# A change to a kernel

A Trainium2 kernel in Tile for eight cores. Each change is traced through the code before it is run; then its result is given, and at the end why.

## The inputs

From the reference program:

~~~python
D_MODEL = 2048
BATCH = 1
SEQ = 256
DEPTH = 1
DA_HEADS = 8
DA_HEAD_DIM = 64
DA_V_DIM = 2 * DA_HEAD_DIM
NSA_HEADS = 16
NSA_KV_GROUPS = 4
NSA_HEADS_PER_GROUP = NSA_HEADS // NSA_KV_GROUPS
NSA_HEAD_DIM = 64
CMP_BLOCK = 32
CMP_STRIDE = 16
CMP_HIDDEN = 256
SLC_BLOCK = 64
SLC_TOPK = 16
N_LOCAL_BLOCKS = 2
WINDOW = 512
Q_BLOCK = 128
REL_BUCKETS = 32
REL_MAX_DIST = 128
REL_HEADS = DA_HEADS + NSA_HEADS
PEER_HEADS = 8
PEER_NKEYS = 128
PEER_EXPERTS = PEER_NKEYS * PEER_NKEYS
PEER_KEY_DIM = 128
PEER_TOPK = 16
PEER_CHUNK = 128
DN_ALPHA = (2 * DEPTH) ** 0.25
DN_BETA = (8 * DEPTH) ** -0.25
LN_EPS = 1e-5
NEG = -1e30
FORCE_SCORE = 1e4
DA_QK_W = DA_HEADS * 2 * DA_HEAD_DIM
DA_V_W = DA_HEADS * DA_V_DIM
NSA_Q_W = NSA_HEADS * NSA_HEAD_DIM
NSA_KV_W = NSA_KV_GROUPS * NSA_HEAD_DIM
NSA_GATE_W = 3 * NSA_HEADS
IN_SIZES = (DA_QK_W, DA_QK_W, DA_V_W, NSA_Q_W, NSA_KV_W, NSA_KV_W, NSA_KV_W, NSA_KV_W, NSA_KV_W, NSA_KV_W, NSA_GATE_W, D_MODEL, D_MODEL)
~~~

The reference program's inputs, by name, type and shape, before any split over the cores:

~~~text
x: bfloat16 [1, 256, 2048]
w_in: bfloat16 [1, 2048, 9776]
da_lam_q: bfloat16 [1, 2, 64]
da_lam_k: bfloat16 [1, 2, 64]
da_subln_g: bfloat16 [1, 128]
cmp_pe_k: bfloat16 [1, 32, 64]
cmp_w1_k: bfloat16 [1, 2048, 256]
cmp_w2_k: bfloat16 [1, 256, 64]
cmp_pe_v: bfloat16 [1, 32, 64]
cmp_w1_v: bfloat16 [1, 2048, 256]
cmp_w2_v: bfloat16 [1, 256, 64]
w_branch_da: bfloat16 [1, 1024, 2048]
w_branch_nsa: bfloat16 [1, 1024, 2048]
w_out: bfloat16 [1, 2048, 2048]
ln1_g: bfloat16 [1, 2048]
ln1_b: bfloat16 [1, 2048]
peer_wq: bfloat16 [1, 2048, 1024]
peer_subkey1: bfloat16 [1, 128, 64]
peer_subkey2: bfloat16 [1, 128, 64]
peer_u: bfloat16 [1, 16384, 2048]
peer_v: bfloat16 [1, 16384, 2048]
ln2_g: bfloat16 [1, 2048]
ln2_b: bfloat16 [1, 2048]
rel_bias: bfloat16 [32, 24]
~~~

## The kernel

This version passes the check below. Parts that the changes do not touch are left out, as marked.

~~~python
import numpy as np
import concourse.bass as bass
from concourse import mybir
BF = mybir.dt.bfloat16
F32 = mybir.dt.float32
U32 = mybir.dt.uint32
AF = mybir.ActivationFunctionType
ALU = mybir.AluOpType
AX = mybir.AxisListType
GROUPS = [list(range(8))]
AXES = ("core_a", "core_b", "hbm")
ALPHA = 2.0 ** 0.25
NEG = -1e30
EPS = 1e-5
GC = 2.0 * 0.7978845608028654
def input_shard_spec():
    return {
        "peer_u": (None, AXES, None),
        "peer_v": (None, AXES, None),
        "w_branch_da": (None, None, AXES),
        "w_branch_nsa": (None, None, AXES),
        "w_out": (None, None, AXES),
        "peer_wq": (None, None, AXES),
    }
def _buckets():
    dist = np.arange(256)
    n = dist.astype(np.float32)
    nf = np.maximum(n, np.float32(1))
    large = 16 + (
        np.log(nf / np.float32(16)) / np.float32(np.log(8.0)) * np.float32(16)
    ).astype(np.int32)
    large = np.minimum(large, 31)
    return np.where(dist < 16, dist, large)
def _consts():
# ... lines 35 to 41 left out
    for qt in range(2):
# ... lines 43 to 52 left out
    for j in range(383):
        d = 255 - j
        if d >= 0:
            m[bk[d], j] = 1.0
        else:
            m[32, j] = 1.0
    return c.astype(bf), m.astype(bf)
def kernel(tc, ins, outs):
    nc = tc.nc
    V, S, P, T, Q = nc.vector, nc.scalar, nc.gpsimd, nc.tensor, nc.sync
    pid = nc.partition_id()
    pidh = pid // 2
    cst_np, m_np = _consts()
    cst_d = nc.inline_tensor(cst_np, name="cst_tab")
    m_d = nc.inline_tensor(m_np, name="bkt_tab")
    w_in = ins["w_in"][0]
    with tc.sbuf_pool(name="keep", bufs=1) as kp, tc.sbuf_pool(name="ring", bufs=1) as rg:
        NA, NU = 10, 16
        def col(w, c0, n):
            return w[:, bass.ds(c0, n)].rearrange("(k p) c -> p k c", p=128)
        def slot(shape):
            return rg.tile(shape, BF, name="ra", bufs=NA)
        def big(shape):
            return rg.tile(shape, BF, name="big", bufs=5)
        cst = kp.tile([128, 768], BF, name="cst")
        ident = cst[:, 0:128]
        anti = cst[:, 128:256]
        iota = cst[:, 256:384]
        bk = kp.tile([33, 384], BF, name="bk")
        tab = kp.tile([33, 3], BF, name="tab")
        V.memset(tab[32:33, :], NEG)
        xT = big([128, 16, 256])
        oT = kp.tile([128, 2, 256], BF, name="oT")
        sg = kp.tile([128, 4, 256], BF, name="sg")
        ones = kp.tile([128, 1], BF, name="ones")
        V.memset(ones[:], 1.0)
        avg8 = kp.tile([8, 128], F32, name="avg8")
        V.memset(avg8[:], 1.0 / 2048.0)
        idf = kp.tile([128, 128], F32, name="idf")
        epst = kp.tile([128, 1], F32, name="epst")
        V.memset(epst[:], EPS)
        one = kp.tile([128, 1], F32, name="one")
        V.memset(one[:], 1.0)
        psum = tc.psum_pool(name="psf", bufs=1)
        pq = psum.__enter__()
        class PS:
            NB = {"acc": 2, "log": 2, "wtp": 1, "tp": 1, "ut": 2}
            def tile(self, shape, dt, name):
                return pq.tile(shape, dt, name=name, bufs=self.NB[name])
        pp = PS()
        front = tc.sbuf_pool(name="front", bufs=1)
        fp = front.__enter__()
        S.preload_act_table_set("natural_log_exp_and_others")
        ET = mybir.EngineType
        xn = [slot([128, 2048]) for _ in range(2)]
        lqk = fp.tile([128, 2, 2, 64], BF, name="lqk")
        subg = fp.tile([128, 1], BF, name="subg")
        pen = fp.tile([32, 2, 64], BF, name="pen")
        ldm = tc.manual_schedule(engines={ET.Pool, ET.SP})
        ldm.__enter__()
        warm = fp.tile([128, 512], BF, name="warm")
        V.memset(warm[:], 0.0)
        tabf = fp.tile([32, 24], BF, name="tabf")
        Q.dma_start(out=tabf[:], in_=ins["rel_bias"][:, :])
        S.dma_start(out=bk[:], in_=m_d[:, :])
        S.dma_start(out=xn[1][:], in_=ins["x"][0][128:256, :])
        Q.dma_start(out=cst[:], in_=cst_d[:, :])
        Q.dma_start(out=xn[0][:], in_=ins["x"][0][0:128, :])
        pv = nc.vector.partition_id()
        V.tensor_copy(tab[0:32, 0:1], tabf[:, bass.ds(pv, 1)])
        V.tensor_copy(tab[0:32, 1:3], tabf[:, bass.ds(pv * 2 + 8, 2)])
        bps = pp.tile([3, 384], F32, name="acc")
        T.matmul(bps[:], lhsT=tab[:], rhs=bk[:], start=True, stop=True)
        bsb = fp.tile([3, 384], BF, name="bsb")
        V.tensor_copy(bsb[:], bps[:])
        def keep_warm(ps, n):
            for _ in range(n):
                T.matmul(ps, lhsT=warm[:, 0:ps.shape[0]], rhs=warm[:, 0:ps.shape[1]], start=True, stop=True)
        wps = pp.tile([128, 512], F32, name="acc")
        keep_warm(wps[:], 8)
        vecd = nc.dram_tensor("biasvec", [3, 384], BF, kind="Internal")
        Q.dma_start(out=vecd[:, :], in_=bsb[:])
        V.tensor_copy(idf[:], ident)
        trev = fp.tile([128, 3, 256], BF, name="trev")
        P.dma_start(out=pen[:, 0, :], in_=ins["cmp_pe_k"][0])
        P.dma_start(out=pen[:, 1, :], in_=ins["cmp_pe_v"][0])
        def col_load(out, c0, n):
            Q.dma_start(out=out, in_=col(w_in, c0, n))
        def wl(parts):
            t = slot([128, 16, 128])
            o = 0
            for c0, n in parts:
                col_load(t[:, :, o:o + n], c0, n)
                o += n
            return t
        def kvoff(kind):
            return pidh * 64 + (4096 + 256 * kind)
        w1 = []
        def w1_load():
            l8 = len(w1)
            t = slot([128, 8, 256])
            for i, nm in enumerate(("cmp_w1_k", "cmp_w1_v")):
                Q.dma_start(out=t[64 * i:64 * i + 64],
                            in_=ins[nm][0][l8 * 512:l8 * 512 + 512, :].rearrange("(l d) c -> d l c", d=64))
            w1.append(t)
        wqn = wl([(pid * 128 + 3072, 128)])
        Q.dma_start(out=trev[:], in_=bass.AP(vecd, 0, [[1, 128], [384, 3], [1, 256]]))
        wkk = wl([(kvoff(2), 64), (kvoff(4), 64)])
        wgs = fp.tile([128, 16, 6], BF, name="wgs")
        col_load(wgs[:], pid * 6 + 5632, 6)
        wkv = wl([(kvoff(0), 64), (kvoff(1), 64)])
        w1_load()
        w1_load()
        w1_load()
        w1_load()
        wqd = wl([(pid * 128, 128)])
        wkd = wl([(pid * 128 + 1024, 128)])
        wv = big([128, 16, 256])
        col_load(wv[:, :, 128:192], kvoff(3), 64)
        col_load(wv[:, :, 192:256], kvoff(5), 64)
        col_load(wv[:, :, 0:128], pid * 128 + 2048, 128)
        wmg = [[], []]
        wb = [None, None]
        for b in (1, 0):
            for hk in range(2):
                t = slot([128, 8, 256])
                Q.dma_start(out=t[:], in_=w_in[hk * 1024:hk * 1024 + 1024, bass.ds(pid * 256 + (5680 + 2048 * b), 256)]
                            .rearrange("(k p) c -> p k c", p=128))
                wmg[b].append(t)
        for b in (1, 0):
            nm = ("w_branch_da", "w_branch_nsa")[b]
            wb[b] = kp.tile([128, 8, 256], BF, name=nm + "_s")
            Q.dma_start(out=wb[b][:], in_=ins[nm][0].rearrange("(k p) c -> p k c", p=128))
        uns = []
        bulk = []
        def bulk_load(out, in_, after=None):
            h = out.shape[1] // 2
            for s in (slice(0, h), slice(h, 2 * h)):
                ld = Q.dma_start(out=out[:, s], in_=in_[:, s])
                if after is not None:
                    tc.add_manual_dep(ld.ins, after.ins.name, mybir.DependencyInfo(
                        mybir.DependencyClass.Sync, mybir.DependencyReason.DATA), reason="background load")
                    after = None
                if len(bulk) >= 3:
                    tc.add_manual_dep(ld.ins, bulk[-3].ins.name, mybir.DependencyInfo(
                        mybir.DependencyClass.Sync, mybir.DependencyReason.DATA), reason="background load")
                bulk.append(ld)
        def uload(n):
            for _ in range(n):
                e = len(uns)
                un = slot([128, 2048])
                bulk_load(un[:], ins["peer_u"][0][e * 128:(e + 1) * 128, :])
                uns.append(un)
        uload(3)
        wo = kp.tile([128, 16, 256], BF, name="wo")
        for hk in range(2):
            bulk_load(wo[:, hk * 8:hk * 8 + 8, :],
                      ins["w_out"][0][hk * 1024:hk * 1024 + 1024, :].rearrange("(k p) c -> p k c", p=128))
        uload(7)
        wq = kp.tile([128, 16, 128], BF, name="wq")
        w2k = fp.tile([128, 2, 64], BF, name="w2k")
        P.dma_start(out=w2k[:], in_=ins["cmp_w2_k"][0].rearrange("(k p) d -> p k d", p=128))
        w2v = fp.tile([128, 2, 64], BF, name="w2v")
# ... lines 216 to 219 left out
        sk = kp.tile([128, 2, 64], BF, name="sk")
        P.dma_start(out=sk[:, 0, :], in_=ins["peer_subkey1"][0])
        P.dma_start(out=sk[:, 1, :], in_=ins["peer_subkey2"][0])
        lno = kp.tile([128, 2, 2], BF, name="lno")
        P.dma_start(out=lno[:, 0, :], in_=ins["ln1_g"][0][bass.ds(pid * 256, 256)].rearrange("(k p) -> p k", p=128))
        P.dma_start(out=lno[:, 1, :], in_=ins["ln1_b"][0][bass.ds(pid * 256, 256)].rearrange("(k p) -> p k", p=128))
        ln2 = kp.tile([128, 2, 256], BF, name="ln2")
        for i, nm in enumerate(("ln2_g", "ln2_b")):
            P.dma_start(out=ln2[:, i, :], in_=ins[nm][0].rearrange("(q o c) -> q o c", q=8, o=1).to_broadcast([8, 16, 256]))
        subgf = fp.tile([128, 1], F32, name="subgf")
# ... lines 230 to 233 left out
        for tt in range(2):
            for g in range(2):
                tp = pp.tile([128, 8, 128], BF, name="log")
                for k in range(8):
                    kk_ = g * 8 + k
                    T.transpose(tp[:, k, :], xn[tt][:, kk_ * 128:(kk_ + 1) * 128], ident)
                if g == 0:
                    V.tensor_copy(xT[:, g * 8:g * 8 + 8, tt * 128:(tt + 1) * 128], tp[:])
                else:
                    S.copy(xT[:, g * 8:g * 8 + 8, tt * 128:(tt + 1) * 128], tp[:])
        def projT(lhs, w=0):
            ps = pp.tile([128, 256], F32, name="acc")
            keep_warm(ps[:], w)
            for k in range(16):
                T.matmul(ps[:], lhsT=lhs(k), rhs=xT[:, k, :], start=(k == 0), stop=(k == 15))
            return ps
        def diag(scal, nm):
            d = fp.tile([128, 128], BF, name=nm)
            V.tensor_scalar(out=d[:], in0=ident, scalar1=scal, scalar2=None, op0=ALU.mult)
            return d
        def softmax(ls, nm):
            mxn = fp.tile([128, 2], F32, name="mx" + nm)
            pr = fp.tile([128, 2, 256], BF, name="pr" + nm)
            sm = fp.tile([128, 2], F32, name="sm" + nm)
            for m in range(2):
                nk = ls[m].shape[-1]
                V.tensor_reduce(out=mxn[:, m:m + 1], in_=ls[m], axis=AX.X, op=ALU.max, negate=True)
                S.activation(out=pr[:, m, 0:nk], in_=ls[m], func=AF.Exp,
                             bias=mxn[:, m:m + 1], accum_out=sm[:, m:m + 1])
            return pr, sm
        def logits(nk, qs, q, k, m, tr, tag, w=0):
            lm = pp.tile([128, 256], F32, name=tag)
            keep_warm(lm[:], w)
            T.matmul(lm[:, 0:nk], lhsT=q[64 * m:64 * m + 64, qs], rhs=k[64 * m:64 * m + 64, 0:nk],
                     start=True, stop=False)
            T.matmul(lm[:, 0:nk], lhsT=anti, rhs=trev[:, tr, 256 - nk:256], start=False, stop=True)
            return lm[:, 0:nk]
        def qsl(qt):
            return slice(qt * 128, qt * 128 + 128)
        nlam = fp.tile([128, 1], F32, name="nlam")
        qd = fp.tile([128, 256], BF, name="qd")
        kd = fp.tile([128, 256], BF, name="kd")
        qnf = fp.tile([128, 256], F32, name="qnf")
        qn = fp.tile([128, 256], BF, name="qn")
        qsw = fp.tile([128, 256], BF, name="qsw")
        kk = fp.tile([128, 256], BF, name="kk")
        vn = fp.tile([128, 2, 256], BF, name="vn")
        gsg = fp.tile([128, 2, 6], F32, name="gsg")
        kB = fp.tile([128, 272], BF, name="kB")
        kA = fp.tile([128, 256], BF, name="kA")
        def proj_v(c0):
            for tt in range(2):
                ps = pp.tile([128, 512], F32, name="ut" if c0 else "acc")
                if tt == 0 and c0:
                    keep_warm(ps[:], 3)
                ps = ps[:, 0:128]
                for k in range(16):
                    T.matmul(ps, lhsT=xT[:, k, tt * 128:(tt + 1) * 128], rhs=wv[:, k, c0:c0 + 128],
                             start=(k == 0), stop=(k == 15))
                if tt == 0 and c0 == 0:
                    V.tensor_copy(vn[:, tt, c0:c0 + 128], ps)
                else:
                    S.copy(vn[:, tt, c0:c0 + 128], ps)
        def lam():
            lpr = fp.tile([128, 2, 64], F32, name="lpr")
            V.tensor_tensor(out=lpr[:], in0=lqk[:, 0], in1=lqk[:, 1], op=ALU.mult)
            lsm = fp.tile([128, 2], F32, name="lsm")
            V.tensor_reduce(out=lsm[:], in_=lpr[:], axis=AX.X, op=ALU.add)
            S.activation(out=lsm[:], in_=lsm[:], func=AF.Exp)
            V.tensor_tensor(out=nlam[:], in0=lsm[:, 1:2], in1=lsm[:, 0:1], op=ALU.subtract)
            V.tensor_scalar(out=nlam[:], in0=nlam[:], scalar1=-0.2, scalar2=None, op0=ALU.add)
        def da(qt):
            nkb = qt + 1
            nk = 128 * nkb
            qs = qsl(qt)
            pr, rs = softmax([logits(nk, qs, qd, kd, m, 0, ("log", "acc")[qt]) for m in range(2)], f"d{qt}")
            yield
            V.reciprocal(rs[:], rs[:])
            w2_ = fp.tile([128, 1], F32, name=f"w2_{qt}")
            V.tensor_tensor(out=w2_[:], in0=rs[:, 1:2], in1=nlam[:], op=ALU.mult)
            d0 = diag(rs[:, 0:1], f"d0{qt}")
            d1 = diag(w2_[:], f"d1{qt}")
            wt_ps = pp.tile([128, 2, 128], F32, name="wtp")
            for kb in range(nkb):
                T.matmul(wt_ps[:, kb, :], lhsT=pr[:, 0, kb * 128:kb * 128 + 128], rhs=d0[:], start=True, stop=False)
                T.matmul(wt_ps[:, kb, :], lhsT=pr[:, 1, kb * 128:kb * 128 + 128], rhs=d1[:], start=False, stop=True)
            wt = fp.tile([128, 2, 128], BF, name=f"wt{qt}")
            V.tensor_copy(wt[:, 0:nkb, :], wt_ps[:, 0:nkb, :])
            yield
            o_ps = pp.tile([128, 128], F32, name="tp")
            for kb in range(nkb):
                T.matmul(o_ps[:], lhsT=wt[:, kb, :], rhs=vn[:, kb, 0:128], start=(kb == 0), stop=(kb == nkb - 1))
            junk = fp.tile([128, 128], BF, name="junk")
            ssq = fp.tile([128, 1], F32, name=f"ssq{qt}")
# ... lines 328 to 330 left out
            on = fp.tile([128, 128], BF, name=f"on{qt}")
            V.tensor_scalar(out=on[:], in0=o_ps[:], scalar1=ssq[:], scalar2=0.8, op0=ALU.mult, op1=ALU.mult)
            yield
            ot_ps = pp.tile([128, 128], BF, name="wtp")
            T.transpose(ot_ps[:], on[:], ident)
            V.tensor_scalar(out=oT[:, 0, qs], in0=ot_ps[:], scalar1=subgf[:], scalar2=None, op0=ALU.mult)
            yield
        cm = {}
        def cmp():
            hp = fp.tile([16, 2, 256], F32, name="hp")
            pss = [pp.tile([16, 256], F32, name="ut") for _ in range(2)]
            for l in range(32):
                src = kA if l < 16 else kB
                for i in range(2):
                    T.matmul(pss[i][:], lhsT=src[64 * i:64 * i + 64, l:l + 241:16],
                             rhs=w1[l // 8][64 * i:64 * i + 64, l % 8, :], start=(l == 0), stop=(l == 31))
                if l % 8 == 7:
                    yield
            V.tensor_copy(hp[:, 0, :], pss[0][:])
            S.copy(hp[:, 1, :], pss[1][:])
            yield
            hpw = pp.tile([128, 512], F32, name="tp")
            keep_warm(hpw[:], 3)
            hps = hpw[:, 0:64].rearrange("p (a b) -> p a b", a=4)
            for i in range(2):
                for j in range(2):
                    T.matmul(hps[:, i * 2 + j, 0:15], lhsT=hp[:, i, j * 128:(j + 1) * 128], rhs=sel16[:, 0:15],
                             start=True, stop=True)
            hx = fp.tile([128, 4, 15], F32, name="hx")
            V.tensor_copy(hx[:], hps[:, :, 0:15])
            hu = fp.tile([128, 4, 15], F32, name="hu")
            V.tensor_tensor(out=hu[:], in0=hx[:], in1=hx[:], op=ALU.mult)
            V.tensor_scalar(out=hu[:], in0=hu[:], scalar1=0.044715, scalar2=1.0, op0=ALU.mult, op1=ALU.add)
            V.tensor_tensor(out=hu[:], in0=hu[:], in1=hx[:], op=ALU.mult)
# ... lines 365 to 369 left out
            hTk = fp.tile([128, 2, 15], F32, name="hTk")
            V.tensor_tensor(out=hTk[:], in0=hu[:, 0:2], in1=hx[:, 0:2], op=ALU.mult)
            hTv = fp.tile([128, 2, 15], BF, name="hTv")
            V.tensor_tensor(out=hTv[:], in0=hu[:, 2:4], in1=hx[:, 2:4], op=ALU.mult)
            yield
            kps = pp.tile([128, 16], F32, name="tp")
# ... lines 376 to 378 left out
            kcc = fp.tile([128, 16], F32, name="kcc")
            V.tensor_copy(kcc[:, 0:15], kps[:, 0:15])
            vps = pp.tile([15, 64], F32, name="wtp")
            for j in range(2):
                T.matmul(vps[:], lhsT=hTv[:, j, :], rhs=w2v[:, j, :], start=(j == 0), stop=(j == 1))
            vcc = fp.tile([15, 64], BF, name="vcc")
# ... lines 385 to 387 left out
            lcps = [pp.tile([128, 2, 16], F32, name="ut") for _ in range(2)]
            for qt in range(2):
                for i in range(2):
                    T.matmul(lcps[i][:, qt, 0:15], lhsT=qnf[64 * i:64 * i + 64, qsl(qt)],
                             rhs=kcc[64 * i:64 * i + 64, 0:15], start=True, stop=True)
            lcs = fp.tile([128, 2, 2, 15], F32, name="lcs")
# ... lines 394 to 396 left out
            cmx = fp.tile([128, 4], F32, name="cmx")
# ... lines 398 to 402 left out
            pcb = fp.tile([128, 4, 16], BF, name="pcb")
# ... lines 404 to 407 left out
            csm = fp.tile([128, 4], F32, name="csm")
# ... lines 409 to 415 left out
            cps = pp.tile([16, 4, 128], F32, name="wtp")
            for g in range(4):
                T.matmul(cps[0:15, g, :], lhsT=pcb[:, g, 0:15], rhs=dcs[g][:], start=True, stop=True)
            pct = fp.tile([16, 4, 128], BF, name="pct")
            S.copy(pct[0:15], cps[0:15])
            cm["p"] = pct
            yield
        pts = [fp.tile([128, 2, 2, 2, 128], BF, name=f"pt{qt}") for qt in range(2)]
        def nsa(qt, i):
            nkb = qt + 1
            nk = 128 * nkb
            pr, rs = softmax([logits(nk, qsl(qt), qn if b == i else qsw, kk, b, 1 + i, ("log", "acc")[i], 4 - 4 * min(qt + i + b, 1)) for b in range(2)], f"n{i}{qt}")
            yield
            V.reciprocal(rs[:], rs[:])
            V.tensor_tensor(out=rs[:], in0=rs[:], in1=gsg[:, qt, 3 * i + 1:3 * i + 3], op=ALU.mult)
            p_ps = pp.tile([128, 2, 2, 128], F32, name="wtp" if i == 0 else "tp")
            keep_warm(p_ps[:].rearrange("p a b c -> p (a b c)"), (4, 1)[qt] if i == 0 else 1)
            for b in range(2):
                db = diag(rs[:, b:b + 1], f"db{i}{b}")
                for kb in range(nkb):
                    T.matmul(p_ps[:, b, kb, :], lhsT=pr[:, b, kb * 128:kb * 128 + 128], rhs=db[:],
                             start=True, stop=True)
            if i == 0:
                V.tensor_copy(pts[qt][:, i, :, 0:nkb, :], p_ps[:, :, 0:nkb, :])
            else:
                S.copy(pts[qt][:, i, :, 0:nkb, :], p_ps[:, :, 0:nkb, :])
            yield
        def nsa_out(qt):
            nkb = qt + 1
            on_ps = pp.tile([128, 128], F32, name="ut")
            for i in range(2):
                oo = on_ps[64 * i:64 * i + 64, :]
                for b in range(2):
                    for kb in range(nkb):
                        T.matmul(oo, lhsT=vn[:, kb, 128 + 64 * b:192 + 64 * b], rhs=pts[qt][:, i, b, kb, :],
                                 start=(b == 0 and kb == 0), stop=False)
                T.matmul(oo, lhsT=cm["v"][:], rhs=cm["p"][0:15, 2 * qt + i, :], start=False, stop=True)
            if qt == 0:
                V.tensor_copy(oT[:, 1, qsl(qt)], on_ps[:])
            else:
                S.copy(oT[:, 1, qsl(qt)], on_ps[:])
        gps = {}
        def gate_mm(b, jt, q):
            if q == 0:
                gps[b, jt] = pp.tile([128, 256], F32, name="log")
            for k in range(4 * q, 4 * q + 4):
                T.matmul(gps[b, jt][:], lhsT=wmg[b][k // 8][:, k % 8, jt * 128:jt * 128 + 128], rhs=xT[:, k, :],
                         start=(k == 0), stop=(k == 15))
        sges = {}
        def gate_cl(b, jt):
            sges[b, jt] = fp.tile([128, 256], F32, name="sge", bufs=4)
            V.tensor_scalar(out=sges[b, jt][:], in0=gps[b, jt][:], scalar1=-80.0, scalar2=None, op0=ALU.max)
        def gate_ev(b, jt):
            sge = sges[b, jt]
            S.activation(out=sge[:], in_=sge[:], func=AF.Exp, scale=-1.0)
            S.activation(out=sge[:], in_=sge[:], func=AF.Ln, bias=one[:])
            S.activation(out=sg[:, b * 2 + jt, :], in_=sge[:], func=AF.Exp, scale=-1.0)
        def allgather(dst, src, repeat, **kw):
            with tc.collective(replica_groups=GROUPS, shared_outs=[dst], sems=1) as cc:
                (sem,) = cc.sems
                inc = cc.remote_dma_broadcast_einops(dst, src, remote_sem=sem, repeat=repeat, **kw)
                cc.wait_inc(sem, inc, acquire=[dst])
        def alltoall(dst, src, rearrange, **kw):
            with tc.collective(replica_groups=GROUPS, shared_outs=[dst], sems=1) as cc:
                (sem,) = cc.sems
                inc = cc.remote_dma_broadcast_einops(dst, src, remote_sem=sem, rearrange=rearrange, **kw)
                cc.wait_inc(sem, inc, acquire=[dst])
        sel16 = fp.tile([16, 16], F32, name="sel16")
        V.tensor_copy(sel16[:], cst[0:16, 464:480])
        w2kf = fp.tile([128, 2, 2, 64], F32, name="w2kf")
        P.tensor_copy(out=w2kf[:, :, 0, :], in_=w2k[:])
        P.tensor_copy(out=w2kf[:, :, 1, :], in_=w2k[:])
        da0, da1, cg = da(0), da(1), cmp()
        n = [[nsa(qt, i) for i in range(2)] for qt in range(2)]
        oall = big([128, 2, 8, 256])
        ps = projT(lambda k: wqn[:, k, :])
        S.activation(out=qn[:], in_=ps[:], func=AF.Copy, scale=0.125)
        V.tensor_scalar(out=qnf[:], in0=ps[:], scalar1=0.125, scalar2=None, op0=ALU.mult)
        ps = pp.tile([128, 256], F32, name="acc")
        keep_warm(ps[:], 4)
        T.matmul(ps[:], lhsT=cst[:, 512:640], rhs=qn[:], start=True, stop=True)
        V.tensor_copy(qsw[:], ps[:])
        pps = pp.tile([128, 32], BF, name="tp")
        T.transpose(pps[:], pen[:].rearrange("p a d -> p (a d)"), ident[0:32, 0:32])
        V.tensor_copy(kA[:, 240:256], pps[:, 0:16])
        V.tensor_copy(kB[:, 256:272], pps[:, 16:32])
        ps = projT(lambda k: wkk[:, k, :], 9)
        S.copy(kk[:], ps[:])
        next(n[0][0])
        ps = pp.tile([128, 2, 8], F32, name="acc")
        for tt in range(2):
            for k in range(16):
                T.matmul(ps[:, tt, 0:6], lhsT=xT[:, k, tt * 128:(tt + 1) * 128], rhs=wgs[:, k, :],
                         start=(k == 0), stop=(k == 15))
        V.tensor_scalar(out=gsg[:], in0=ps[:, :, 0:6], scalar1=-80.0, scalar2=None, op0=ALU.max)
        S.activation(out=gsg[:], in_=gsg[:], func=AF.Exp, scale=-1.0)
        V.tensor_scalar(out=gsg[:], in0=gsg[:], scalar1=1.0, scalar2=None, op0=ALU.add)
        V.reciprocal(gsg[:], gsg[:])
        next(n[0][1])
        ps = projT(lambda k: wkv[:, k, :], 6)
        V.tensor_copy(kB[:, 0:256], ps[:])
        S.copy(kA[:, 0:240], ps[:, 0:240])
        next(n[0][0])
        lam()
        next(n[1][0])
        next(cg)
        next(n[0][1])
        next(n[1][1])
        next(cg)
        next(n[1][0])
        next(cg)
        next(n[1][1])
        next(cg)
        next(cg)
        ps = projT(lambda k: wqd[:, k, :])
        V.tensor_scalar(out=qd[:], in0=ps[:], scalar1=0.125, scalar2=None, op0=ALU.mult)
        next(cg)
        ps = projT(lambda k: wkd[:, k, :])
        S.copy(kd[:], ps[:])
        next(cg)
        next(da0)
        next(cg)
        next(da1)
        next(cg)
        next(da0)
        proj_v(128)
        next(cg)
        next(da1)
        proj_v(0)
        next(cg)
        next(da0)
        nsa_out(0)
        nsa_out(1)
        next(da1)
        gate_mm(1, 0, 0)
        next(da0)
        gate_mm(1, 0, 1)
        gate_mm(1, 0, 2)
        next(da1)
        with tc.collective(replica_groups=GROUPS, shared_outs=[oall[:]], sems=2) as cc:
            inc = [cc.remote_dma_broadcast_einops(oall[:, b], oT[:, b, :], remote_sem=cc.sems[b],
                                                  repeat="R p f -> S p R f") for b in (1, 0)]
            for b in (1, 0):
                cc.wait_inc(cc.sems[b], inc[1 - b], acquire=[oall[:, b]])
        gate_mm(1, 0, 3)
        gate_cl(1, 0)
        gate_ev(1, 0)
        for q in range(4):
            gate_mm(1, 1, q)
        gate_cl(1, 1)
        gate_ev(1, 1)
        for q in range(4):
            gate_mm(0, 0, q)
        gate_cl(0, 0)
        gate_ev(0, 0)
        bps2 = [pp.tile([128, 2, 256], F32, name="acc") for _ in range(2)]
        def branch(jt, b):
            for c in range(8):
                T.matmul(bps2[jt][:, b, :], lhsT=wb[b][:, c, jt * 128:jt * 128 + 128], rhs=oall[:, b, c, :],
                         start=(c == 0), stop=(c == 7))
        for q in range(4):
            gate_mm(0, 1, q)
        gate_cl(0, 1)
        gate_ev(0, 1)
        branch(0, 1)
        branch(1, 1)
        front.__exit__(None, None, None)
        mid = tc.sbuf_pool(name="mid", bufs=1, reuse_waits="tile")
        mp = mid.__enter__()
        uload(4)
        bulk_load(wq[:], ins["peer_wq"][0].rearrange("(k p) c -> p k c", p=128))
        uload(2)
        def f2():
            return mp.tile([128, 2, 256], F32, name="f2", bufs=4)
        uTs = []
        def ut(n, both=True, names=("ut",)):
            for _ in range(n):
                e, g = len(uTs) // 2, len(uTs) % 2
                if g == 0:
                    uT = rg.tile([128, 16, 128], BF, name="uT", bufs=NU)
                else:
                    uT = uTs[-1]
                tp = pp.tile([128, 8, 128], BF, name=names[len(uTs) % len(names)])
                for k in range(8):
                    T.transpose(tp[:, k, :], uns[e][:, (g * 8 + k) * 128:(g * 8 + k + 1) * 128], ident)
                if both and g == 0:
                    V.tensor_copy(uT[:, 0:8, :], tp[:])
                else:
                    S.copy(uT[:, g * 8:g * 8 + 8, :], tp[:])
                uTs.append(uT)
        mx = mp.tile([128, 2, 256], BF, name="mx")
        mall = big([128, 8, 2, 256])
        t0 = mp.tile([128, 2, 256], F32, name="t0")
        for jt in range(2):
            V.tensor_tensor(out=t0[:, jt, :], in0=bps2[jt][:, 1, :], in1=sg[:, 2 + jt, :], op=ALU.mult)
        for jt in range(2):
            branch(jt, 0)
            t1 = mp.tile([128, 256], F32, name="t1")
            V.tensor_tensor(out=t1[:], in0=bps2[jt][:, 0, :], in1=sg[:, jt, :], op=ALU.mult)
            V.tensor_tensor(out=mx[:, jt, :], in0=t0[:, jt, :], in1=t1[:], op=ALU.add)
        with tc.collective(replica_groups=GROUPS, shared_outs=[mall[:]], sems=2) as cc:
            inc = [cc.remote_dma_broadcast_einops(mall[:, :, b, :], mx[:, b, :], remote_sem=cc.sems[b],
# ... lines 618 to 620 left out
        lnof = kp.tile([128, 2, 2], F32, name="lnof")
        V.tensor_copy(lnof[:], lno[:])
        xo = f2()
        V.tensor_scalar(out=xo[:], in0=xT[:, bass.ds(pv * 2, 2), :], scalar1=ALPHA, scalar2=None, op0=ALU.mult)
        ut(8, names=("ut", "log"))
        zz = mp.tile([128, 2, 2, 256], BF, name="zz")
        zf = f2()
        zps = [pp.tile([128, 256], F32, name="acc") for _ in range(2)]
        sps = pp.tile([1, 512], F32, name="tp")
        for kb in range(2):
            for jt in range(2):
                for k in range(8):
                    T.matmul(zps[jt][:], lhsT=wo[:, 2 * k + kb, jt * 128:jt * 128 + 128], rhs=mall[:, k, kb, :],
                             start=(kb == 0 and k == 0), stop=(kb == 1 and k == 7))
        for jt in range(2):
            V.tensor_tensor(out=zf[:, jt, :], in0=xo[:, jt, :], in1=zps[jt][:], op=ALU.add)
            S.activation(out=zz[:, jt, 1, :], in_=zf[:, jt, :], func=AF.Square)
            V.tensor_copy(zz[:, jt, 0, :], zf[:, jt, :])
        for jt in range(2):
            T.matmul(sps[:], lhsT=ones[:], rhs=zz[:, jt].rearrange("p a t -> p (a t)"), start=(jt == 0), stop=(jt == 1))
        st = mp.tile([1, 512], F32, name="st")
        V.tensor_copy(st[:], sps[:])
        sall = mp.tile([8, 512], F32, name="sall")
        allgather(sall[:], st[:], "R p f -> S (R p) f")
        ut(4, names=("ut", "log"))
        bps = pp.tile([128, 2, 256], F32, name="acc")
        T.matmul(bps[:].rearrange("p a t -> p (a t)"), lhsT=avg8[:], rhs=sall[:], start=True, stop=True)
        var = mp.tile([128, 256], F32, name="var")
        S.activation(out=var[:], in_=bps[:, 0, :], func=AF.Square)
        V.tensor_tensor(out=var[:], in0=bps[:, 1, :], in1=var[:], op=ALU.subtract)
        S.activation(out=var[:], in_=var[:], func=AF.Ln, bias=epst[:])
        S.activation(out=var[:], in_=var[:], func=AF.Exp, scale=-0.5)
        V.tensor_tensor(out=zf[:], in0=zf[:], in1=bps[:, 0:1, :].to_broadcast([128, 2, 256]), op=ALU.subtract)
        hb = mp.tile([128, 2, 256], BF, name="hb")
        hT = big([128, 16, 256])
        for b in range(2):
            V.tensor_tensor(out=zf[:, b, :], in0=zf[:, b, :], in1=var[:], op=ALU.mult)
            if b == 0:
                S.activation(out=hb[:, b, :], in_=zf[:, b, :], func=AF.Identity, scale=lnof[:, 0, b:b + 1],
                             bias=lnof[:, 1, b:b + 1])
            else:
                V.tensor_scalar(out=hb[:, b, :], in0=zf[:, b, :], scalar1=lnof[:, 0, b:b + 1],
                                scalar2=lnof[:, 1, b:b + 1], op0=ALU.mult, op1=ALU.add)
        allgather(hT[:].rearrange("p (r b) f -> p r b f", b=2), hb[:], "R p b f -> S p R b f")
        skp = pp.tile([128, 128], BF, name="tp")
        T.transpose(skp[:], sk[:].rearrange("p a d -> p (a d)"), ident)
        skT = mp.tile([128, 128], BF, name="skT")
        V.tensor_copy(skT[:], skp[:])
        ut(12, names=("ut", "log"))
        ga = big([128, 16, 256])
        aps = {}
        def um(e, k0=0, k1=16):
            if e % 2 == 0 and k0 == 0:
                aps[e // 2] = pp.tile([128, 2, 256], F32, name=("log", "log", "wtp", "ut", "ut")[e // 2 % 5])
            ps = aps[e // 2]
            for k in range(k0, k1):
                T.matmul(ps[:, e % 2, :], lhsT=uTs[2 * e][:, k, :], rhs=hT[:, k, :], start=(k == 0), stop=(k == 15))
        def gelu(p):
            S.activation(out=ga[:, 2 * p:2 * p + 2, :], in_=aps[p][:], func=AF.Gelu_apprx_tanh)
        qps = pp.tile([128, 256], F32, name="acc")
        for k in range(16):
            T.matmul(qps[:], lhsT=wq[:, k, :], rhs=hT[:, k, :], start=(k == 0), stop=(k == 15))
        qh = mp.tile([128, 256], BF, name="qh")
        qhc = V.tensor_copy(qh[:], qps[:])
        um(0, 0, 5)
        sc = mp.tile([128, 4, 128], F32, name="f2", bufs=4)
        for hf in range(2):
            scp = pp.tile([128, 2, 128], F32, name="acc")
# ... lines 689 to 693 left out
        sc2 = mp.tile([128, 4, 128], F32, name="f2", bufs=4)
        tv = mp.tile([128, 4, 16], F32, name="tv")
        ti = mp.tile([128, 4, 16], U32, name="ti")
        def top16(jobs):
            for vals, vals2, ov, oi in jobs:
                V.max(out=ov[:, 0:8], in_=vals)
            for vals, vals2, ov, oi in jobs:
                V.match_replace(out=vals2, in_to_replace=ov[:, 0:8], in_values=vals, imm_value=-3e38)
            for vals, vals2, ov, oi in jobs:
                V.max(out=ov[:, 8:16], in_=vals2)
            for vals, vals2, ov, oi in jobs:
                V.max_index(out=oi[:, 0:8], in_max=ov[:, 0:8], in_values=vals)
            for vals, vals2, ov, oi in jobs:
                V.max_index(out=oi[:, 8:16], in_max=ov[:, 8:16], in_values=vals2)
# ... lines 708 to 710 left out
        for tt in range(2):
# ... lines 712 to 714 left out
        cv = mp.tile([128, 2, 16], F32, name="cv")
        ci = mp.tile([128, 2, 16], U32, name="ci")
        top16([(cand[:, tt, :], cand2[:, tt, :], cv[:, tt, :], ci[:, tt, :]) for tt in range(2)])
        ncm = mp.tile([128, 2], F32, name="ncm")
        V.tensor_scalar(out=ncm[:], in0=cv[:, :, 0], scalar1=-1.0, scalar2=None, op0=ALU.mult)
        tif = mp.tile([128, 4, 16], F32, name="tif")
        V.tensor_copy(tif[:], ti[:])
        cab = mp.tile([128, 2, 2, 16], U32, name="cab")
        V.tensor_scalar(out=cab[:, 0], in0=ci[:], scalar1=4, scalar2=None, op0=ALU.logical_shift_right)
        V.tensor_scalar(out=cab[:, 1], in0=ci[:], scalar1=15, scalar2=None, op0=ALU.bitwise_and)
        cabf = mp.tile([128, 2, 2, 16], F32, name="cabf")
        V.tensor_copy(cabf[:], cab[:])
        it16 = cst[:, 448:464]
        rt = mp.tile([128, 2, 3, 16], BF, name="rt")
        for hf in range(2):
            eq = mp.tile([128, 2, 16, 16], F32, name="f2", bufs=4)
# ... lines 731 to 738 left out
        um(1)
        ut(2, False)
        um(2)
        ut(2, False)
        um(3)
        ut(2, False)
        um(4)
        ut(2, False)
        um(5)
        ge = mp.tile([128, 2, 16], F32, name="ge")
        gs = mp.tile([128, 2], F32, name="gs")
        for tt in range(2):
# ... lines 751 to 753 left out
        V.tensor_tensor(out=rt[:, :, 2, :], in0=ge[:], in1=gs[:].unsqueeze(2).to_broadcast([128, 2, 16]), op=ALU.mult)
# ... lines 755 to 758 left out
        rtT = mp.tile([48, 8, 2, 16], BF, name="rtT")
        rps = pp.tile([48, 2, 128], BF, name="tp")
        for tt in range(2):
            T.transpose(rps[:, tt, :], rt[:, tt].rearrange("p c k -> p (c k)"), ident)
        V.tensor_copy(rtT[:].rearrange("p s a t -> p a s t"), rps[:].rearrange("p a (s t) -> p a s t", s=8))
        rD = mp.tile([128, 3, 32], BF, name="rD")
# ... lines 765 to 768 left out
        rf = mp.tile([128, 3, 32], F32, name="rf")
# ... lines 770 to 772 left out
        def gbuild(q4):
            a, q2 = q4 // 4, q4 % 4
            gp = pp.tile([128, 4, 128], F32, name="acc")
            for j in range(4):
                t = q4 * 4 + j
                oa = mp.tile([128, 128], BF, name="oa", bufs=6)
                ob = mp.tile([128, 128], BF, name="ob", bufs=6)
# ... lines 780 to 787 left out
        def gmul(a):
            for e4 in range(4):
                o = ga[:, 4 * e4:4 * e4 + 4, 128 * a:128 * a + 128].rearrange("p e (r t) -> p e r t", r=8)
                V.tensor_tensor(out=o, in0=o, in1=Grbuf[:, a, :, 4 * e4:4 * e4 + 4, :].rearrange("p r e t -> p e r t"),
                                op=ALU.mult)
        for e in range(8, 16):
            um(e)
            if e % 2 == 1 and e < 15:
                gelu(e // 2)
            gbuild(e - 8)
# ... lines 798 to 800 left out
        blk = mp.tile([128, 128], F32, name="blk")
# ... lines 802 to 804 left out
        for e in range(16):
            vt = slot([128, 2048]) if e < NA else rg.tile([128, 2048], BF, name="uT", bufs=NU)
            bulk_load(vt[:], ins["peer_v"][0][e * 128:(e + 1) * 128, :],
                      qhc if e == 0 else None)
            vts.append(vt)
        pbc = tc.psum_pool(name="psb", bufs=1, reuse_waits="tile")
        pb = pbc.__enter__()
        def expert_out(tt, e0, e1, cs=(0, 1, 2, 3)):
            for e in range(e0, e1):
                for c in cs:
                    T.matmul(yps[tt][c][:], lhsT=ga[:, e, tt * 128:tt * 128 + 128],
                             rhs=vts[e][:, c * 512:(c + 1) * 512], start=(e == 0), stop=(e == 15))
        yo = [mp.tile([128, 256], BF, name=f"yo{tt}") for tt in range(2)]
        ybs = [rg.tile([128, 2048], BF, name="uT", bufs=NU) for _ in range(2)]
        def evac(tt, cs):
            for c in cs:
                if c % 2 == 0:
                    V.tensor_copy(ybs[tt][:, c * 512:(c + 1) * 512], yps[tt][c][:])
                elif c == 3 and len(cs) == 1:
                    V.tensor_copy(ybs[tt][:, 1536:1792], yps[tt][3][:, 0:256])
                    S.copy(ybs[tt][:, 1792:2048], yps[tt][3][:, 256:512])
                else:
                    S.copy(ybs[tt][:, c * 512:(c + 1) * 512], yps[tt][c][:])
        def reduce(tt, parts):
            yb = ybs[tt]
            with tc.collective(replica_groups=GROUPS, shared_outs=[yo[tt][parts[0][0] * 32:parts[-1][-1] * 32 + 32, :]],
# ... lines 831 to 833 left out
                for n_, cs in enumerate(parts):
                    src = yb[:, cs[0] * 512:cs[-1] * 512 + 512]
                    dst = yo[tt][cs[0] * 32:cs[-1] * 32 + 32, :]
                    inc = cc.remote_dma_broadcast_einops(dst, src, remote_sem=cc.sems[n_],
                                                         reduce="R (S t) (q c) -> S (q t) c", op=ALU.add,
                                                         sizes={"q": 2 * len(cs), "S": 8})
                    waits.append((cc.sems[n_], inc, dst, src))
                for s_, inc, dst, src in waits:
                    cc.wait_inc(s_, inc, acquire=[dst], acquire_for_writing=[src])
        def norm(tt):
            y = mp.tile([128, 256], F32, name=f"y{tt}")
            sts = mp.tile([128, 2], F32, name=f"sts{tt}")
            jk = mp.tile([128, 256], BF, name="jk")
# ... lines 847 to 849 left out
            mps = pb.tile([128, 2], F32, name=f"y{tt}0")
            T.matmul(mps[:], lhsT=blk[:], rhs=sts[:], start=True, stop=True)
            mm = mp.tile([128, 2], F32, name=f"mm{tt}")
            V.tensor_copy(mm[:], mps[:])
            vr = mp.tile([128, 1], F32, name=f"vr{tt}")
# ... lines 855 to 860 left out
            yf = mp.tile([128, 256], BF, name=f"yf{tt}")
            V.scalar_tensor_tensor(out=yf[:], in0=y[:], scalar=vr[:], in1=ln2[:, 1, :], op0=ALU.mult, op1=ALU.add)
            yall = [rg.tile([128, 1024], BF, name="uT", bufs=NU) for _ in range(2)]
# ... lines 864 to 871 left out
        yps = [[pb.tile([128, 512], F32, name=f"y0{c}") for c in range(4)]]
        expert_out(0, 0, 6)
        hres = f2()
        hq = mp.tile([128, 16, 2, 48], BF, name="hq")
        P.memset(hq[:], 0.0)
        hps2 = pb.tile([128, 2, 256], F32, name="y10")
        V.tensor_copy(hq[:, :, :, 16:32],
                      hT[:].rearrange("p k (a t) -> p k a t", a=2)[:, :, :, bass.ds(pv * 16, 16)])
        for tt in range(2):
            for qh in range(4):
# ... lines 882 to 889 left out
        yps.append([pb.tile([128, 512], F32, name=f"y1{c}") for c in range(4)])
# ... lines 891 to 906 left out
~~~

## The check

Each version is built for the chip and then run in the instruction-level simulator with its race detector on. The run must end, and the outputs must be finite and agree with the reference within bounds. A version can fail by a data race, a semaphore race, a deadlock, NaN or inf, wrong values, a read of memory that it has not written, or a refusal by the build. The simulator fills memory that was never written with NaN and refuses most reads of bytes that still belong to an earlier tile. Tile gives a tile its slot at its first write; tiles of one tag take their slots in the order in which the code first writes them, while other ready work may be reordered; a deadlock over slots is found when the kernel is built.

## Change 1, to the kernel above

~~~diff
--- before.py
+++ after.py
@@ -96,8 +96,12 @@
         psum = tc.psum_pool(name="psf", bufs=1)
         pq = psum.__enter__()
         class PS:
-            NB = {"acc": 2, "log": 2, "wtp": 1, "tp": 1, "ut": 2}
+            NB = {"acc": 1, "gt": 1, "log": 2, "wtp": 1, "tp": 1, "ut": 2}
+            turn = None
             def tile(self, shape, dt, name):
+                if name == "acc" and self.turn is not None:
+                    name = ("acc", "gt")[self.turn]
+                    self.turn = 1 - self.turn
                 return pq.tile(shape, dt, name=name, bufs=self.NB[name])
         pp = PS()
         front = tc.sbuf_pool(name="front", bufs=1)
@@ -161,24 +165,24 @@
         wgs = fp.tile([128, 16, 6], BF, name="wgs")
         col_load(wgs[:], pid * 6 + 5632, 6)
         wkv = wl([(kvoff(0), 64), (kvoff(1), 64)])
-        w1_load()
-        w1_load()
-        w1_load()
-        w1_load()
+        wmg = [[], []]
+        wb = [None, None]
+        def wmg_load(b):
+            for hk in range(2):
+                t = slot([128, 8, 256])
+                Q.dma_start(out=t[:], in_=w_in[hk * 1024:hk * 1024 + 1024, bass.ds(pid * 256 + (5680 + 2048 * b), 256)]
+                            .rearrange("(k p) c -> p k c", p=128))
+                wmg[b].append(t)
+        wmg_load(1)
+        for _ in range(4):
+            w1_load()
         wqd = wl([(pid * 128, 128)])
         wkd = wl([(pid * 128 + 1024, 128)])
         wv = big([128, 16, 256])
         col_load(wv[:, :, 128:192], kvoff(3), 64)
         col_load(wv[:, :, 192:256], kvoff(5), 64)
+        wmg_load(0)
         col_load(wv[:, :, 0:128], pid * 128 + 2048, 128)
-        wmg = [[], []]
-        wb = [None, None]
-        for b in (1, 0):
-            for hk in range(2):
-                t = slot([128, 8, 256])
-                Q.dma_start(out=t[:], in_=w_in[hk * 1024:hk * 1024 + 1024, bass.ds(pid * 256 + (5680 + 2048 * b), 256)]
-                            .rearrange("(k p) c -> p k c", p=128))
-                wmg[b].append(t)
         for b in (1, 0):
             nm = ("w_branch_da", "w_branch_nsa")[b]
             wb[b] = kp.tile([128, 8, 256], BF, name=nm + "_s")
@@ -284,8 +288,6 @@
         def proj_v(c0):
             for tt in range(2):
                 ps = pp.tile([128, 512], F32, name="ut" if c0 else "acc")
-                if tt == 0 and c0:
-                    keep_warm(ps[:], 3)
                 ps = ps[:, 0:128]
                 for k in range(16):
                     T.matmul(ps, lhsT=xT[:, k, tt * 128:(tt + 1) * 128], rhs=wv[:, k, c0:c0 + 128],
@@ -306,7 +308,7 @@
             nkb = qt + 1
             nk = 128 * nkb
             qs = qsl(qt)
-            pr, rs = softmax([logits(nk, qs, qd, kd, m, 0, ("log", "acc")[qt]) for m in range(2)], f"d{qt}")
+            pr, rs = softmax([logits(nk, qs, qd, kd, m, 0, (("log", "log"), ("acc", "tp"))[qt][m]) for m in range(2)], f"d{qt}")
             yield
             V.reciprocal(rs[:], rs[:])
             w2_ = fp.tile([128, 1], F32, name=f"w2_{qt}")
@@ -350,7 +352,6 @@
             S.copy(hp[:, 1, :], pss[1][:])
             yield
             hpw = pp.tile([128, 512], F32, name="tp")
-            keep_warm(hpw[:], 3)
             hps = hpw[:, 0:64].rearrange("p (a b) -> p a b", a=4)
             for i in range(2):
                 for j in range(2):
@@ -424,12 +425,11 @@
         def nsa(qt, i):
             nkb = qt + 1
             nk = 128 * nkb
-            pr, rs = softmax([logits(nk, qsl(qt), qn if b == i else qsw, kk, b, 1 + i, ("log", "acc")[i], 4 - 4 * min(qt + i + b, 1)) for b in range(2)], f"n{i}{qt}")
+            pr, rs = softmax([logits(nk, qsl(qt), qn if b == i else qsw, kk, b, 1 + i, (("log", "log"), ("acc", "tp"))[i][b], 4 - 4 * min(qt + i + b, 1)) for b in range(2)], f"n{i}{qt}")
             yield
             V.reciprocal(rs[:], rs[:])
             V.tensor_tensor(out=rs[:], in0=rs[:], in1=gsg[:, qt, 3 * i + 1:3 * i + 3], op=ALU.mult)
             p_ps = pp.tile([128, 2, 2, 128], F32, name="wtp" if i == 0 else "tp")
-            keep_warm(p_ps[:].rearrange("p a b c -> p (a b c)"), (4, 1)[qt] if i == 0 else 1)
             for b in range(2):
                 db = diag(rs[:, b:b + 1], f"db{i}{b}")
                 for kb in range(nkb):
@@ -457,7 +457,7 @@
         gps = {}
         def gate_mm(b, jt, q):
             if q == 0:
-                gps[b, jt] = pp.tile([128, 256], F32, name="log")
+                gps[b, jt] = pp.tile([128, 256], F32, name="gt")
             for k in range(4 * q, 4 * q + 4):
                 T.matmul(gps[b, jt][:], lhsT=wmg[b][k // 8][:, k % 8, jt * 128:jt * 128 + 128], rhs=xT[:, k, :],
                          start=(k == 0), stop=(k == 15))
@@ -499,7 +499,7 @@
         T.transpose(pps[:], pen[:].rearrange("p a d -> p (a d)"), ident[0:32, 0:32])
         V.tensor_copy(kA[:, 240:256], pps[:, 0:16])
         V.tensor_copy(kB[:, 256:272], pps[:, 16:32])
-        ps = projT(lambda k: wkk[:, k, :], 9)
+        ps = projT(lambda k: wkk[:, k, :], 6)
         S.copy(kk[:], ps[:])
         next(n[0][0])
         ps = pp.tile([128, 2, 8], F32, name="acc")
@@ -512,71 +512,78 @@
         V.tensor_scalar(out=gsg[:], in0=gsg[:], scalar1=1.0, scalar2=None, op0=ALU.add)
         V.reciprocal(gsg[:], gsg[:])
         next(n[0][1])
-        ps = projT(lambda k: wkv[:, k, :], 6)
+        ps = projT(lambda k: wkv[:, k, :], 4)
         V.tensor_copy(kB[:, 0:256], ps[:])
         S.copy(kA[:, 0:240], ps[:, 0:240])
+        gate_mm(1, 0, 0)
         next(n[0][0])
-        lam()
         next(n[1][0])
-        next(cg)
+        gate_mm(1, 0, 1)
         next(n[0][1])
         next(n[1][1])
-        next(cg)
+        lam()
+        next(cg)
+        gate_mm(1, 0, 2)
         next(n[1][0])
         next(cg)
         next(n[1][1])
-        next(cg)
-        next(cg)
+        gate_mm(1, 0, 3)
+        gate_cl(1, 0)
+        next(cg)
+        gate_ev(1, 0)
+        next(cg)
+        gate_mm(1, 1, 0)
+        next(cg)
+        gate_mm(1, 1, 1)
+        next(cg)
+        gate_mm(1, 1, 2)
         ps = projT(lambda k: wqd[:, k, :])
         V.tensor_scalar(out=qd[:], in0=ps[:], scalar1=0.125, scalar2=None, op0=ALU.mult)
         next(cg)
+        next(cg)
+        gate_mm(1, 1, 3)
+        next(cg)
         ps = projT(lambda k: wkd[:, k, :])
+        gate_cl(1, 1)
         S.copy(kd[:], ps[:])
-        next(cg)
         next(da0)
         next(cg)
         next(da1)
+        gate_ev(1, 1)
+        proj_v(128)
         next(cg)
         next(da0)
-        proj_v(128)
-        next(cg)
+        gate_mm(0, 0, 0)
         next(da1)
-        proj_v(0)
-        next(cg)
-        next(da0)
+        gate_mm(0, 0, 1)
         nsa_out(0)
         nsa_out(1)
+        gate_mm(0, 0, 2)
+        gate_mm(0, 0, 3)
+        gate_cl(0, 0)
+        proj_v(0)
+        next(da0)
+        gate_mm(0, 1, 0)
         next(da1)
-        gate_mm(1, 0, 0)
+        gate_mm(0, 1, 1)
         next(da0)
-        gate_mm(1, 0, 1)
-        gate_mm(1, 0, 2)
         next(da1)
         with tc.collective(replica_groups=GROUPS, shared_outs=[oall[:]], sems=2) as cc:
             inc = [cc.remote_dma_broadcast_einops(oall[:, b], oT[:, b, :], remote_sem=cc.sems[b],
                                                   repeat="R p f -> S p R f") for b in (1, 0)]
             for b in (1, 0):
                 cc.wait_inc(cc.sems[b], inc[1 - b], acquire=[oall[:, b]])
-        gate_mm(1, 0, 3)
-        gate_cl(1, 0)
-        gate_ev(1, 0)
-        for q in range(4):
-            gate_mm(1, 1, q)
-        gate_cl(1, 1)
-        gate_ev(1, 1)
-        for q in range(4):
-            gate_mm(0, 0, q)
-        gate_cl(0, 0)
         gate_ev(0, 0)
+        gate_mm(0, 1, 2)
+        gate_mm(0, 1, 3)
+        gate_cl(0, 1)
+        gate_ev(0, 1)
+        PS.turn = 0
         bps2 = [pp.tile([128, 2, 256], F32, name="acc") for _ in range(2)]
         def branch(jt, b):
             for c in range(8):
                 T.matmul(bps2[jt][:, b, :], lhsT=wb[b][:, c, jt * 128:jt * 128 + 128], rhs=oall[:, b, c, :],
                          start=(c == 0), stop=(c == 7))
-        for q in range(4):
-            gate_mm(0, 1, q)
-        gate_cl(0, 1)
-        gate_ev(0, 1)
         branch(0, 1)
         branch(1, 1)
         front.__exit__(None, None, None)
~~~

### Trace

1. Hunks in order.
 - `PS.NB`: "acc" goes from 2 to 1, a new tag "gt" gets 1, and `turn` can rename "acc" requests.
 - Load order: `wmg_load(1)` now precedes the four `w1_load()`, and `wmg_load(0)` precedes the `wv[:, :, 0:128]` load. Both use the "ra" ring of 10.
 - `proj_v`, `cmp` and `nsa` each lose a `keep_warm` call.
 - `da` and `nsa`: the second logits tile of the "acc" variant moves to "tp".
 - `gate_mm` takes its tile from "gt" instead of "log".
 - The main sequence: gate pieces, `lam`, `proj_v` and the generator steps are reordered, and warm counts drop (9 to 6, 6 to 4).
 - `PS.turn = 0` is set before `bps2`.

2. Bank total. 1+1+2+1+1+2 = 8, the 8 banks that the Trainium skill gives per partition. The largest "gt" tile is `bps2`, [128,2,256] fp32, which is 2048 bytes and one bank. The build has the space.

3. Does `turn` work? `PS.turn = 0` sets the class attribute. The first renamed call reads it through `self`, and `self.turn = 1 - self.turn` then makes an instance attribute. Before that it is None, so early "acc" stays "acc". `bps2[0]` goes to acc, `bps2[1]` to gt, `zps` to acc and gt, `bps` to acc, `qps` to gt, the two `scp` to acc and gt, and the `gp` tiles alternate. Every key exists in `NB`.

4. Can fixed alternation deadlock? `zps` needs both `bps2` tiles released; their last reads are the two `t1` products, before `zps`. `bps` keeps acc until the subtraction on `zf`; `qps` takes gt, and `scp` takes acc only later in the code. The readers of `bps` depend on no later acc tile. Closed for the printed tiles.

5. Is one "acc" bank enough in the front? The order is `bps`, `wps`, the wqn projection, `qsw`, `kk`, `gsg`, nsa(0,1) m=0, wkv, nsa(1,1) m=0, wqd, wkd, da(1) m=0, then `proj_v(0)` twice. The question is whether two must be live together. `softmax([logits(...) for m in range(2)])` builds both logits before reading either. The new pairs are `("acc", "tp")[m]`, so they lie in different banks. Each other tile but `wps`, which nothing reads, is read out in the lines that follow it: `S.copy(kd[:], ps[:])` follows `gate_cl(1, 1)`, but that call reads only `gps`. No cycle.

6. "tp" with one bank. `pps` is emptied into `kA` and `kB` before n[0][1] starts. Logits m=1 of n[0][1] is read by its softmax in the same `next`. `p_ps` of i=1 comes at the second `next` and is copied to `pts`. n[1][1] then takes "tp" again, after n[0][1]'s copy. `hpw` is read by `V.tensor_copy(hx[:], hps[:, :, 0:15])` and `kps` by `kcc`. da(1)'s logits and the two `o_ps` tiles follow. None is read only after a later "tp" write that it depends on.

7. "gt" and its accumulation. `gps[1,0]` lives from `gate_mm(1, 0, 0)` to `gate_cl(1, 0)`, which precedes `gate_mm(1, 1, 0)`. `gate_cl(1, 1)` precedes `gate_mm(0, 0, 0)`; `gate_cl(0, 0)` precedes `gate_mm(0, 1, 0)`; `gate_cl(0, 1)` precedes `bps2`. The group stays open across other matmuls: could a foreign `start=True` clear its bits? The Trainium skill's PSUM page says that `first_mm` clears only the bank that holds its output, and no other tag shares the gt bank. Quarters q=0..3 cover k=0..15, with start at 0 and stop at 15. The sums are whole.

8. "ut" and "wtp". `pss` holds both ut banks until `next(cg)` 5. `proj_v(128)` now falls between `next(cg)` 10 and 11. Could `lcps` still hold ut there? The copy to `lcs` and several yields are in left-out lines; those reads need nothing from `proj_v`, so if the stage that reads `lcps` is written ahead of `proj_v(128)`, a slot wait would end. `wtp` is taken by `wt_ps` only after `next(cg)` 11, when `cps` has been copied to `pct`.

9. Generator counts. `next(cg)` before: 11. After: one after `lam`, one between the n[1] steps, four around the gates to `gate_mm(1, 1, 2)`, three around wqd, one after da0, one after `proj_v(128)`: 11. So `cm["p"]` and `cm["v"]` exist before `nsa_out`, as far as the partly omitted `cmp` allows. Each `n[qt][i]` gets two steps and each da four. Nothing raises StopIteration and no `oT` write is dropped.

10. Producers before consumers. The third step of da0 reads `vn[:, kb, 0:128]`; `proj_v(0)` stands just before it, and da1's third step comes later. `nsa_out` reads `vn[:, kb, 128:]`, written by `proj_v(128)` earlier, and all `pts`. `nlam` comes from `lam()` before da's second step. `gsg` is complete before any second nsa step. `oT` is complete before the collective: both fourth steps precede it. All four `gate_ev` precede the `sg` reads and `front.__exit__`; "sge" has 4 buffers for 4 tiles.

11. Does a removed `keep_warm` leave unwritten bytes read? `p_ps` is read as `[:, :, 0:nkb, :]`, exactly what the b and kb loops write. `hps` is read at 0:15 and written at 0:15. `proj_v` writes all 128 columns that it copies. The "tp" logits return `lm[:, 0:nk]`. Nothing unwritten is read.

12. The "ra" ring in SP order: xn×2, wqn, wkk, wkv, wmg1×2, w1×3 make 10. The fourth w1 and wqd wait for the xn transposes, wkd for wqn, and wmg0×2 for wkk and wkv. Are these releases earlier than any need of the blocked loads? Projections wqn, wkk and wkv use only tiles already loaded, and `gate_mm(1, 0, 0)` uses wmg1, also loaded. The `wv[:, :, 0:128]` load behind wmg0 waits only for wkv's projection. `uload(3)` takes three slots freed by w1. `wo` has its own tile. `uload(7)` needs the fourth w1, wmg1×2, wqd, wkd and wmg0×2: exactly seven, all freed by `gate_mm(0, 1, 3)`, which needs nothing from these loads. No cycle.

13. Moved reads: `wmg_load` writes both halves of `wmg[b]`, and `wmg[b][k // 8]` reads them; the offsets are unchanged. `gate_cl` is VectorE reading PSUM, as the skill allows.

14. Weighing. The riskiest access is the single "acc" bank under paired logits; `("acc", "tp")` closes it, and the early `gate_cl` calls close "gt". What remains is the left-out part of `cmp`. The forecast is that the version passes.

Verdict before the run: it passes the check (chance of passing: 90 in 100).

### Result

The version deadlocked.

~~~text
concourse.bass_interp.DeadlockException: Deadlock detected!
Tile log_287 (needed by I-288, InstMatmult from kernel.py::243) is waiting for a slot of tag 'log' (without tag= or offset=, a tile's tag is its name) of pool 'psf' (bufs=2); all of that tag's slots are held by log_267, log_277.
Tile ra_194 (needed by I-195, InstDMACopy from kernel.py::144) is waiting for a slot of tag 'ra' (without tag= or offset=, a tile's tag is its name) of pool 'ring' (bufs=10); all of that tag's slots are held by ra_131, ra_167, ra_170, ra_175, ra_178, ra_180, ra_182, ra_185, ra_188, ra_191.
If the tiles on a line above must be live at the same time, raise bufs= for their tag or give some of them another tag.
Core 0, ins I-197, InstDMACopy from kernel.py::144 deadlocked waiting for instruction I-195, InstDMACopy from kernel.py::144 to start in instruction I-197
Core 0, ins I-199, InstDMACopy from kernel.py::144 deadlocked waiting for instruction I-197, InstDMACopy from kernel.py::144 to start in instruction I-199
Core 0, ins I-202, InstDMACopy from kernel.py::173 deadlocked waiting for instruction I-200, InstDMACopy from kernel.py::144 to start in instruction I-202
Core 0, ins I-202, InstDMACopy from kernel.py::173 deadlocked waiting for instruction I-197, InstDMACopy from kernel.py::144 to start in instruction I-202
Core 0, ins I-204, InstDMACopy from kernel.py::173 deadlocked waiting for instruction I-202, InstDMACopy from kernel.py::173 to start in instruction I-204
Core 0, ins I-205, InstDMACopy from kernel.py::144 deadlocked waiting for instruction I-204, InstDMACopy from kernel.py::173 to start in instruction I-205
Core 0, ins I-207, InstDMACopy from kernel.py::189 deadlocked waiting for instruction I-205, InstDMACopy from kernel.py::144 to start in instruction I-207
Core 0, ins I-209, InstDMACopy from kernel.py::189 deadlocked waiting for instruction I-207, InstDMACopy from kernel.py::189 to start in instruction I-209
[cut]
~~~

## Trying a fix

`log_287` is the third transpose tile; `log_267` and `log_277` wait for copies into `xT`. `xT` and `wv` share the tag of `big`, and the code first writes `wv` by DMA, before those copies, so `xT` gets its slot only after I-199, the first `wv` load. SP is manually ordered: I-199 waits for I-197 (`wkd`), which waits for I-195 (`wqd`). The ring holds one x tile (`ra_131`), three projection weights, two `wmg`, four `w1`: ten. `wqd` (`ra_194`) needs `xn[1]` released, hence `log_287`: a cycle. `wmg_load(1)` ahead of `wv` set it off; before, only eleven ring tiles preceded `wv`, and the eleventh needed only `xn[0]`. The message is cut. A repair must start `wv` before `wqd`; moving its first two loads keeps both early gate loads. No other printed tag shows the slip.

~~~diff
--- before.py
+++ after.py
@@ -177,9 +177,9 @@
         for _ in range(4):
             w1_load()
-        wqd = wl([(pid * 128, 128)])
-        wkd = wl([(pid * 128 + 1024, 128)])
         wv = big([128, 16, 256])
         col_load(wv[:, :, 128:192], kvoff(3), 64)
         col_load(wv[:, :, 192:256], kvoff(5), 64)
+        wqd = wl([(pid * 128, 128)])
+        wkd = wl([(pid * 128 + 1024, 128)])
         wmg_load(0)
         col_load(wv[:, :, 0:128], pid * 128 + 2048, 128)
~~~

Eleven ring tiles now precede `wv`; the eleventh needs only the transposes of `xn[0]`, which fit the two log banks without a copy. Then `xT` gets its slot, `xn[1]` is released for `wqd`, and the first three projections free slots for `wkd` and `wmg0`. No space total changes. The remaining risk is a second slot cycle in PSUM, in left-out readers of `lcps`, `scp` or `gp`; the printed order shows none, so passing is likely. Chance of passing: 87 in 100.

The patched version passed the check.

The pass confirms that the first two `wv` loads ahead of `wqd` break the cycle; the patched version was not run on a chip. It cures the fault and keeps the change, but queues `wqd` and `wkd` behind those loads. "A repair must start `wv` before `wqd`" is too strong: a first write to `xT` ahead of `wv` also gives `xT` its slot first. The forecast's remaining risk was a guess at left-out readers.

## Why change 1 failed

The rule is stated under "The check": tiles of one tag are first written in the order in which the code writes them. The order of the `big(...)` calls does not count. Before the change `wkd` was the last ring tile ahead of `wv`, and the transposes of `xn[0]` alone freed a slot for it. Those transposes need no slot for `xT`, since their two results can wait in PSUM.

On a chip. The build stops while the instructions are being ordered, so no program exists and nothing reaches a chip.

The trace in hindsight. Step 12 counted the ring correctly, including "The fourth w1 and wqd wait for the xn transposes", but assumed that those transposes finish freely. Its sentence "Projections wqn, wkk and wkv use only tiles already loaded" is false, because they also read `xT`. Its sentence that the `wv[:, :, 0:128]` load "waits only for wkv's projection" is false as well: on SP that load also stands behind `wqd`, which waits for `xn[1]`. Its closing "No cycle." is therefore false too, and so is step 14's claim that what remains is the left-out part of `cmp`. Its "SP order" also lists `xn[1]`, which `S.dma_start` loads; the count of ten is not affected.

No step visited tag "big". Step 1 named only "ra" for the load hunk, though that hunk moves loads ahead of `wv = big([128, 16, 256])`. `xT = big(...)` stands early, but the transpose loop that first writes `xT` stands after the `wv` loads; comparing first writes would have shown it.

Step 12's own count also gave a second block before `wv`: `wkd`, the 13th, needs `wqn` released by a projection that reads `xT`. The patched version puts the first `wv` loads ahead of both `wqd` and `wkd`, so no run tested this block alone. The counts in steps 2, 7 and 9 hold on recount.

To carry over. When loads are moved on a fixed-order queue, list for every shared tag the order of first writes, not of tile calls. Then check that no load ahead of a tag's earlier first write waits for a slot whose release depends on that tag's later tile.
